# Last block's final normalisation shared between VectorE, ScalarE and GpSimd, with the stores and semaphores that go with it

A Trainium2 kernel in raw Bass, reviewed for correctness before it was run.

## The reference

~~~python
import math
import jax, jax.numpy as jnp
from jax import lax
import numpy as np
D_MODEL = 1024
BATCH = 1
SEQ = 2048
DEPTH = 1
DEC_BATCH = 1
DEC_SEQ = 32
PAST_LEN = 512
CHUNK = 64
N_META = 16
D_LRU = 1024
LRU_HEADS = 8
LRU_BLOCK = D_LRU // LRU_HEADS
LRU_C = 8.0
CONV_W = 4
D_POOL = 1024
POOL_WINDOWS = (2, 4, 8, 16)
POOL_GROUPS = len(POOL_WINDOWS)
POOL_GROUP = D_POOL // POOL_GROUPS
POOL_MAX = 16
D_FF = ((8 * D_MODEL // 3 + 255) // 256) * 256
D_IN = D_LRU + D_POOL + 2 * D_MODEL
EPS = 1e-6
kernel_name = 'hawk_pool_hybrid_stream_step'
def _rmsnorm(x, g):
    x32 = x.astype(jnp.float32)
    y = x32 * lax.rsqrt(jnp.mean(x32 * x32, axis=-1, keepdims=True) + EPS)
    return (y * g.astype(jnp.float32)).astype(x.dtype)
def _causal_conv(x, prev, w, b):
    T = x.shape[1]
    xe = jnp.concatenate([prev, x], axis=1)
    y = b + w[0] * xe[:, 0:T]
    for k in range(1, CONV_W):
        y = y + w[k] * xe[:, k:k + T]
    return y, xe[:, -(CONV_W - 1):]
def _lin_combine(left, right):
    a_l, b_l = left
    a_r, b_r = right
    return a_l * a_r, a_r * b_l + b_r
def _rg_lru(x, pos, h0, w_r, b_r, w_i, b_i, lam):
    B, T, C = x.shape
    xh = x.reshape(B, T, LRU_HEADS, LRU_BLOCK)
    r = jax.nn.sigmoid(jnp.einsum('bthi,hij->bthj', xh, w_r).reshape(B, T, C) + b_r)
    i = jax.nn.sigmoid(jnp.einsum('bthi,hij->bthj', xh, w_i).reshape(B, T, C) + b_i)
    log_a = LRU_C * r.astype(jnp.float32) * jax.nn.log_sigmoid(lam.astype(jnp.float32))
    a = jnp.exp(log_a)
    mult = jnp.sqrt(-jnp.expm1(2.0 * log_a))
    mult = jnp.where((pos == 0)[None, :, None], 1.0, mult)
    bt = mult * (i * x).astype(jnp.float32)
    bt = bt.at[:, 0].add(a[:, 0] * h0.astype(jnp.float32))
    _, h = lax.associative_scan(_lin_combine, (a, bt), axis=1)
    return h.astype(x.dtype), h[:, -1].astype(x.dtype)
def _pool_mix(x, pos, prev, w_g, scale):
    B, T, C = x.shape
    P = POOL_MAX - 1
    xe_raw = jnp.concatenate([prev, x], axis=1)
    xe = xe_raw.astype(jnp.float32)
    cs = jnp.cumsum(xe, axis=1)
    cs = jnp.concatenate([jnp.zeros_like(cs[:, :1]), cs], axis=1)
    outs = []
    for g, w in enumerate(POOL_WINDOWS):
        lo, hi = g * POOL_GROUP, (g + 1) * POOL_GROUP
        s = cs[:, P + 1:P + 1 + T, lo:hi] - cs[:, P + 1 - w:P + 1 - w + T, lo:hi]
        cnt = jnp.minimum(w, pos + 1).astype(jnp.float32)[None, :, None]
        outs.append(s / cnt)
    pooled = jnp.concatenate(outs, axis=-1)
    d = (pooled - xe[:, P:]).astype(x.dtype).reshape(B, T, POOL_GROUPS, POOL_GROUP)
    y = jnp.einsum('btgi,gij->btgj', d, w_g).reshape(B, T, C) * scale
    return y, xe_raw[:, -P:]
def _mixer(xn, pos, conv_prev, h0, pool_prev, w_in, conv_w, conv_b, w_r, b_r, w_i, b_i,
           lam, pool_w, pool_scale, w_br_a, w_br_b, w_out):
    proj = xn @ w_in
    x_a, x_b, g_a, g_b = jnp.split(proj, [D_LRU, D_LRU + D_POOL, D_LRU + D_POOL + D_MODEL], axis=-1)
    c_a, conv_state = _causal_conv(x_a, conv_prev, conv_w, conv_b)
    y_a, h_last = _rg_lru(c_a, pos, h0, w_r, b_r, w_i, b_i, lam)
    y_b, pool_state = _pool_mix(x_b, pos, pool_prev, pool_w, pool_scale)
    merged = jax.nn.sigmoid(g_a) * (y_a @ w_br_a) + jax.nn.sigmoid(g_b) * (y_b @ w_br_b)
    return merged @ w_out, conv_state, h_last, pool_state
def _swiglu(xn, w_gu, w_down):
    gu = xn @ w_gu
    g, u = jnp.split(gu, [D_FF], axis=-1)
    return (jax.nn.silu(g) * u) @ w_down
def setup_inputs(seed: int = 0) -> dict:
    key = jax.random.key(seed)
    ks = jax.random.split(key, 26)
    f32 = jnp.float32
    nrm = lambda k, s, sc: jax.random.normal(k, s, f32) * sc
    u = jax.random.uniform(ks[10], (DEPTH, D_LRU), f32, 0.9, 0.999)
    a_base = u ** (1.0 / LRU_C)
    lam = jnp.log(a_base) - jnp.log1p(-a_base)
    return {
        'x_prompt': nrm(ks[0], (BATCH, SEQ, D_MODEL), 1.0),
        'x_sample': nrm(ks[1], (DEC_BATCH, DEC_SEQ, D_MODEL), 1.0),
        'state_conv': nrm(ks[2], (DEPTH, DEC_BATCH, CONV_W - 1, D_LRU), 1.0),
        'state_lru': nrm(ks[3], (DEPTH, DEC_BATCH, D_LRU), 0.5),
        'state_pool': nrm(ks[4], (DEPTH, DEC_BATCH, POOL_MAX - 1, D_POOL), 1.0),
        'meta_tokens': nrm(ks[5], (N_META, D_MODEL), 1.0),
        'norm1_g': 1.0 + nrm(ks[6], (DEPTH, D_MODEL), 0.05),
        'w_in': nrm(ks[7], (DEPTH, D_MODEL, D_IN), D_MODEL ** -0.5),
        'conv_w': nrm(ks[8], (DEPTH, CONV_W, D_LRU), CONV_W ** -0.5),
        'conv_b': nrm(ks[9], (DEPTH, D_LRU), 0.01),
        'lam': lam,
        'w_r': nrm(ks[11], (DEPTH, LRU_HEADS, LRU_BLOCK, LRU_BLOCK), LRU_BLOCK ** -0.5),
        'b_r': nrm(ks[12], (DEPTH, D_LRU), 0.01),
        'w_i': nrm(ks[13], (DEPTH, LRU_HEADS, LRU_BLOCK, LRU_BLOCK), LRU_BLOCK ** -0.5),
        'b_i': nrm(ks[14], (DEPTH, D_LRU), 0.01),
        'pool_w': nrm(ks[15], (DEPTH, POOL_GROUPS, POOL_GROUP, POOL_GROUP), POOL_GROUP ** -0.5),
        'pool_scale': 1.0 + nrm(ks[16], (DEPTH, D_POOL), 0.05),
        'w_br_a': nrm(ks[17], (DEPTH, D_LRU, D_MODEL), D_LRU ** -0.5),
        'w_br_b': nrm(ks[18], (DEPTH, D_POOL, D_MODEL), D_POOL ** -0.5),
        'w_out': nrm(ks[19], (DEPTH, D_MODEL, D_MODEL), D_MODEL ** -0.5),
        'norm2_g': 1.0 + nrm(ks[20], (DEPTH, D_MODEL), 0.05),
        'w_gu': nrm(ks[21], (DEPTH, D_MODEL, 2 * D_FF), D_MODEL ** -0.5),
        'w_down': nrm(ks[22], (DEPTH, D_FF, D_MODEL), D_FF ** -0.5),
        'final_g': 1.0 + nrm(ks[23], (D_MODEL,), 0.05),
    }
def reference(x_prompt, x_sample, state_conv, state_lru, state_pool, meta_tokens,
              norm1_g, w_in, conv_w, conv_b, lam, w_r, b_r, w_i, b_i, pool_w, pool_scale,
              w_br_a, w_br_b, w_out, norm2_g, w_gu, w_down, final_g):
    B = x_prompt.shape[0]
    meta = jnp.broadcast_to(meta_tokens[None].astype(x_prompt.dtype), (B, N_META, D_MODEL))
    xp = jnp.concatenate([meta, x_prompt], axis=1)
    xs = x_sample
    Tp, Ts = xp.shape[1], xs.shape[1]
    pos_p = jnp.arange(Tp, dtype=jnp.int32)
    pos_s = PAST_LEN + jnp.arange(Ts, dtype=jnp.int32)
    zconv = jnp.zeros((B, CONV_W - 1, D_LRU), xp.dtype)
    zh = jnp.zeros((B, D_LRU), xp.dtype)
    zpool = jnp.zeros((B, POOL_MAX - 1, D_POOL), xp.dtype)
    cp_l, hp_l, pp_l, cs_l, hs_l, ps_l = [], [], [], [], [], []
    for l in range(DEPTH):
        lw = (w_in[l], conv_w[l], conv_b[l], w_r[l], b_r[l], w_i[l], b_i[l], lam[l],
              pool_w[l], pool_scale[l], w_br_a[l], w_br_b[l], w_out[l])
        mp, c_p, h_p, p_p = _mixer(_rmsnorm(xp, norm1_g[l]), pos_p, zconv, zh, zpool, *lw)
        ms, c_s, h_s, p_s = _mixer(_rmsnorm(xs, norm1_g[l]), pos_s, state_conv[l], state_lru[l],
                                   state_pool[l], *lw)
        xp = xp + mp
        xs = xs + ms
        xp = xp + _swiglu(_rmsnorm(xp, norm2_g[l]), w_gu[l], w_down[l])
        xs = xs + _swiglu(_rmsnorm(xs, norm2_g[l]), w_gu[l], w_down[l])
        cp_l.append(c_p); hp_l.append(h_p); pp_l.append(p_p)
        cs_l.append(c_s); hs_l.append(h_s); ps_l.append(p_s)
    y_prompt = _rmsnorm(xp, final_g)[:, N_META:]
    y_sample = _rmsnorm(xs, final_g)
    return (y_prompt, y_sample, jnp.stack(cp_l), jnp.stack(hp_l), jnp.stack(pp_l),
            jnp.stack(cs_l), jnp.stack(hs_l), jnp.stack(ps_l))
_drawn_inputs = setup_inputs
def setup_inputs(seed=0):
    import zlib
    import numpy as np
    out = dict(_drawn_inputs(seed))
    spreads = {}
    factors = {'b_r': 24.251, 'b_i': 8.0}
    for name, (base, spread) in spreads.items():
        noise = np.random.default_rng([zlib.crc32(name.encode()), seed]).standard_normal(out[name].shape)
        drawn = base * np.exp(spread * noise) if base else spread * noise
        out[name] = __import__('jax').numpy.asarray(drawn.astype(out[name].dtype))
    for name, factor in factors.items():
        out[name] = (out[name] * factor).astype(out[name].dtype)
    return out
~~~

## The kernel before

This version passed the check below.

Parts that the change does not touch are left out, as marked.

~~~python
import numpy as np
import concourse.bass as bass
from concourse import mybir
from contextlib import ExitStack
P = 128
D = 1024
KT = D // P
SEQ, META, DEC = 2048, 16, 32
NB = 5
SB = 2
PT = (432, 416, 384, 416, 416)
BW = (432, 416, 416, 416, 416)
LO = (META, 0, 0, 0, 0)
OFF = (0, 432, 848, 1264, 1680)
COLS = 2096
W = 432
LW = 416
CH, PH = 3, 15
WINDOWS = (2, 4, 8, 16)
TW = PH + W
FF = 2816
PART = (0, 128, 256, LW - P)
FT = FF // P
PAIRS = FT // 2
EPS = 1e-6
LRU_C = 8.0
RING = 4
RAW = 3
G1, CW0, CB, BR, BI, LAM, PSC, G2, GF = 0, 1, 5, 6, 7, 8, 9, 10, 11
NCST = 12
S_CP, S_CS, S_HP, S_HS, S_PP, S_PS, NST = 0, 3, 6, 7, 8, 23, 38
LATE = ((), (), (), (0, 1), (3,), (4,), (5,), (6,))
THEN = ((), (), (), (2,), (), (), (), ())
QUAD = ((0, 1, 2), (3, 4, 5))
GA = ((1, 2, 3), (4, 5, 6, 7))
GBP = ((0,), (1, 2), (3,), (4, 5))
# ... lines 37 to 73 left out
ORDER = [name for b in range(NB) for name in pe_order(b)]
JOB = {name: n for n, name in enumerate(ORDER)}
# ... lines 76 to 85 left out
SLOTS = slot_order()
SLOT = {name: n for n, name in enumerate(SLOTS)}
NS = len(SLOTS)
STORED = [name for name in SLOTS if name[1] == 1 and name[0] != "b"] + [("w", 0, j) for j in range(KT)]
RAWS = {(s, i): n for n, (s, _, i) in enumerate(STORED)}
NSIDE = 4 * NB + 4
# ... lines 92 to 114 left out
def build(nc, dx, dwm, dws, dcst, dfix, dst0, dy, dst, fused):
    f32 = mybir.dt.float32
    f32r = mybir.dt.float32r
    ALU = mybir.AluOpType
    ACT = mybir.ActivationFunctionType
    MUL, ADD, SUB = ALU.mult, ALU.add, ALU.subtract
    ctx = ExitStack()
    with ctx:
        def sb(name, shape, dt=f32):
            return ctx.enter_context(nc.sbuf_tensor(name, shape, dt))
        def sem(name):
            return ctx.enter_context(nc.semaphore(name))
# ... lines 127 to 145 left out
        ps = ctx.enter_context(nc.psum_tensor("ps", [P, 8, 512], f32))
        consts_in, tables_in = sem("consts_in"), sem("tables_in")
        x_next, y_kept = [sem(f"x_next{k}") for k in range(KT)], sem("y_kept")
        x_in = [sem(f"x_in{k}") for k in range(KT)]
        raw_in, sraw_in = [sem(f"raw_in{q}") for q in range(RAW)], [sem("sraw_in0"), sem("sraw_in1")]
        w_hi, w_lo, s_hi, s_lo = sem("w_hi"), sem("w_lo"), sem("s_hi"), sem("s_lo")
        y_stored, state_stored = sem("y_stored"), sem("state_stored")
        setup = sem("setup")
        lam_exp, lam_chain, lam_done = sem("lam_exp"), sem("lam_chain"), sem("lam_done")
        ready = sem("ready")
        drained = [sem(f"drained{q}") for q in range(8)]
        sum_hi, sum_lo = sem("sum_hi"), sem("sum_lo")
        sq_done, sq_summed, rstd_done = sem("sq_done"), sem("sq_summed"), [sem(f"rstd_done{q}") for q in range(3)]
        c_base = sem("c_base")
        fused_saved = [sem(f"fused_saved{q}") for q in range(6)]
        xr_done, xn_hi, xn_lo = sem("xr_done"), sem("xn_hi"), sem("xn_lo")
        xa_t, xa_hist, xa_saved, tap, c_hi, c_lo = (sem(n) for n in ("xa_t", "xa_hist", "xa_saved", "tap", "c_hi", "c_lo"))
        tanh_done, a_done, ix_done, a2_done, q_done, mult_done = (sem(n) for n in (
            "tanh_done", "a_done", "ix_done", "a2_done", "q_done", "mult_done"))
        pos0, bt_done, scanned, h_saved, ya_hi, ya_lo = (sem(n) for n in ("pos0", "bt_done", "scanned", "h_saved", "ya_hi", "ya_lo"))
        sig_a, sig_b = sem("sig_a"), sem("sig_b")
        xb_t, xb_hist, xb_saved, wsum, wfix, d_done, d_hi, d_lo = (sem(n) for n in (
            "xb_t", "xb_hist", "xb_saved", "wsum", "wfix", "d_done", "d_hi", "d_lo"))
        merged, m_hi, m_lo = sem("merged"), sem("m_hi"), sem("m_lo")
        x1_hi, x1_lo = sem("x1_hi"), sem("x1_lo")
        silu, sr_done, h_hi, h_lo = sem("silu"), sem("sr_done"), sem("h_hi"), sem("h_lo")
        y_done = sem("y_done")
        last_r = rstd[2][:, 0:16].rearrange("p (q c) -> p q c", q=2)
        eye, last_d = gb[:, 0, 0:P], tmp[:].rearrange("p k c -> p (k c)")[:, 4 * TW:4 * TW + 4 * P]
        eye_in = sem("eye_in")
        last_sum, last_root, last_rstd, last_diag = (sem(n) for n in ("last_sum", "last_root", "last_rstd", "last_diag"))
        block = ctx.enter_context(nc.Block())
        def bank(name):
            return ps[:, JOB[name] % 8, :]
        def chunk(q):
            return main[:].rearrange("p k c -> p (k c)")[:, 512 * (q % 6):512 * (q % 6) + 512]
        def part(j, v):
            if j < 2:
                return tmp[:, 4 * j + v, 0:W]
            n = 4 * (j - 2) + v
            return main[:].rearrange("p k c -> p (k c)")[:, W * n:W * n + W] if n < 7 else sq[:, 0, :]
        def drain(name):
            return drained[JOB[name] % 8], JOB[name] // 8 + 1
        def plain(kind, b):
            return (kind, b) in (("n1", 0), ("n3", NB - 1))
        def sum_parts(kind, b):
            if kind == "n1":
                return xhi[:, 7, 0:BW[b]], xlo[:, 7, 0:BW[b]]
            return hhi[:, 0, :], hlo[:, 0, :]
        def sum_index(kind, b):
            return sq_index(kind, b, 0) // 8 - 1
        def sq_index(kind, b, m):
            at = {"n1": 0 if b == 0 else 16 + 24 * (b - 1), "n2": 8 + 24 * b, "n3": 24 + 24 * b - (8 if b == NB - 1 else 0)}
            return at[kind] + m
        @block.sync
        def _(sp):
            def raw(n):
                if n >= RAW:
                    sp.wait_ge(w_lo, n - RAW + 1)
                s, b, i = SLOTS[n]
                if s == "b":
                    if b == i == 0:
                        for q in range(6):
                            sp.wait_ge(fused_saved[q], 16 * (3 if q < 4 else 2))
                    sp.dma_start(wraw[:, n % RAW, :], fused[i]).then_inc(raw_in[n % RAW], 16)
                else:
                    sp.dma_start(wraw[:, n % RAW, :], dwm[RAWS[(s, i)]]).then_inc(raw_in[n % RAW], 16)
            def save_fused(q):
                sp.wait_ge(*drain(("w", 0, q)))
                g, it, mh = q // 4, q // 2 % 2, q % 2
                k = 2 * g + it
                sp.dma_start(fused[4 * mh:4 * mh + 4, :, k * P:(k + 1) * P].rearrange("m p c -> p m c"),
                             chunk(q).rearrange("p (m c) -> p m c", m=4)).then_inc(fused_saved[q % 6], 16)
            def side_raw(v):
                if v >= 2:
                    sp.wait_ge(s_lo, v - 1)
                sp.dma_start(sraw[:, v % 2, :], dws[4 + v if v < 4 else v % 4]).then_inc(sraw_in[v % 2], 16)
            sp.dma_start(cst[:], dcst).then_inc(consts_in, 16)
            sp.dma_start(xres[:, 0, :], dx[0, :, 0:W]).then_inc(x_in[0], 16)
            for k in (2, 4, 6):
                sp.dma_start(xres[:, k, :], dx[k, :, 0:W]).then_inc(x_in[k], 16)
            raw(1)
            raw(2)
            for q in range(2):
                side_raw(q)
            for dst_, src_ in ((fix, dfix[:, 0:64]), (state, dst0)):
                sp.dma_start(dst_[:], src_).then_inc(tables_in, 16)
            sides = side_before()
            for n in range(RAW, NS):
                for v in sides.get(n, ()):
                    if v < NSIDE:
                        side_raw(v)
                for g in range(4):
                    if n == SLOT[("w", 0, 2 * g + 1)] + 4 + RAW:
                        for q in range(4 * g, 4 * g + 4):
                            save_fused(q)
                raw(n)
            sp.wait_ge(merged, NB * KT)
            sp.dma_start(eye, dfix[:, 64:64 + P]).then_inc(eye_in, 16)
            sp.wait_ge(h_saved, upto(NB, 0, 1, 2))
            sp.wait_ge(xb_saved, upto(NB, 0, 1, 2))
            sp.wait_ge(xa_saved, upto(NB, 0, 1, 2))
            sp.dma_start(dst, state[:]).then_inc(state_stored, 16)
            for m in range(1, KT, 2):
                sp.wait_ge(y_done, 8 * (NB - 1) + m + 1)
                sp.dma_start(dy[m, :, (NB - 1) * LW:], main[:, m, :]).then_inc(y_stored, 16)
            sp.wait_ge(state_stored, 16)
            sp.wait_ge(y_kept, 16 * KT * (NB - 1))
            sp.wait_ge(y_stored, 16 * KT)
        @block.gpsimd
        def _(pool):
            chain = [3]
            pool.wait_ge(lam_chain, 3)
            def link(ins):
                chain[0] += 1
                ins.then_inc(lam_chain, 1)
                pool.wait_ge(lam_chain, chain[0])
            lam = cst[:, LAM, :]
            link(nc.gpsimd.tensor_tensor(lac[:, 3, :], lac[:, 3, :], lac[:, 4, :], MUL))
            link(nc.gpsimd.tensor_tensor(lac[:, 4, :], lac[:, 3, :], lac[:, 3, :], MUL))
            link(nc.gpsimd.tensor_scalar(lac[:, 5, :], lac[:, 4, :], 1.0 / 17, None, MUL))
            for q in (15, 13, 11, 9, 7, 5, 3):
                link(nc.gpsimd.tensor_scalar(lac[:, 5, :], lac[:, 5, :], 1.0 / q, None, ADD))
                link(nc.gpsimd.tensor_tensor(lac[:, 5, :], lac[:, 5, :], lac[:, 4, :], MUL))
            link(nc.gpsimd.tensor_scalar(lac[:, 5, :], lac[:, 5, :], 1.0, None, ADD))
            link(nc.gpsimd.tensor_tensor(lac[:, 5, :], lac[:, 5, :], lac[:, 3, :], MUL))
            link(nc.gpsimd.tensor_scalar(lac[:, 6, :], lam, 0.0, None, ALU.min))
            link(nc.gpsimd.tensor_scalar(lac[:, 5, :], lac[:, 5, :], -2.0, None, MUL))
            link(nc.gpsimd.tensor_tensor(lac[:, 5, :], lac[:, 5, :], lac[:, 6, :], ADD))
            link(nc.gpsimd.tensor_scalar(lac[:, 0, :], lac[:, 5, :], LRU_C, None, MUL))
            nc.gpsimd.tensor_scalar(lac[:, 1, :], lac[:, 5, :], -LRU_C, None, MUL).then_inc(lam_done, 1)
            def conv_parts(b):
                return [(0, PT[b], S_CP)] + ([(PT[b] + CH, DEC, S_CS)] if b == SB else [])
            def conv_history(b, h):
                if h >= 3:
                    pool.wait_ge(tap, upto(b, h - 2, 3, 6))
                elif b:
                    pool.wait_ge(d_done, b * KT)
                if b:
                    pool.wait_ge(xa_saved, upto(b, 0, 1, 2))
                for o, n, s in conv_parts(b):
                    nc.gpsimd.tensor_copy(tbuf[:, h % 3, o:o + CH], state[:, h, s:s + CH]).then_inc(xa_hist, 1)
            def conv_save(b, h):
                pool.wait_ge(xa_hist, upto(b, h + 1, 1, 2))
                if b:
                    pool.wait_ge(xa_t, upto(b, h + 1, 1, 2) - KT)
                else:
                    pool.wait_ge(*drain(("xa", b, h)))
                for o, n, s in conv_parts(b):
                    nc.gpsimd.tensor_copy(state[:, h, s:s + CH], tbuf[:, h % 3, o + n:o + n + CH]).then_inc(xa_saved, 1)
            def conv_copies(b):
                for h in range(KT + 1):
                    if h < KT:
                        conv_history(b, h)
                    if h:
                        conv_save(b, h - 1)
            pool.wait_ge(tables_in, 32)
            for b in range(NB - 1):
                conv_copies(b)
                if b:
                    for m in range(KT):
                        pool.wait_ge(y_done, (b - 1) * KT + m + 1)
                        pool.dma_start(dy[m, :, (b - 1) * LW:b * LW], main[:, m, :]).then_inc(y_kept, 16)
                for m in range(KT):
                    pool.wait_ge(*drain(("o", b, m)))
                    pool.dma_start(xres[:, m, 0:BW[b + 1]], dx[m, :, OFF[b + 1]:OFF[b + 1] + BW[b + 1]]).then_inc(x_next[m], 16)
            conv_copies(NB - 1)
            for m in range(KT):
                pool.wait_ge(y_done, (NB - 2) * KT + m + 1)
                pool.dma_start(dy[m, :, (NB - 2) * LW:(NB - 1) * LW], main[:, m, :]).then_inc(y_kept, 16)
        @block.tensor
        def _(pe):
            def weights(n):
                pe.wait_ge(w_lo, n + 1)
                return wring[:, n % RING, 0, :], wring[:, n % RING, 1, :]
            def side(v):
                pe.wait_ge(s_lo, v + 1)
                return sring[:, v % 2, 0, :], sring[:, v % 2, 1, :]
            def free(name):
                n = JOB[name]
                if n >= 8:
                    pe.wait_ge(drained[n % 8], n // 8)
            def product(out, wh, wl, c, xh, xl, first, last):
                for q, (wt, x) in enumerate(((wh, xh), (wh, xl), (wl, xh))):
                    mm = nc.tensor.matmul(out, wt[:, c * P:(c + 1) * P], x, start=(first and q == 0), stop=(last and q == 2))
                return mm
            def full(name, xh, xl, before=()):
                s, b, i = name
                wh, wl = weights(SLOT[name])
                free(name)
                cols = slice(0, BW[b]) if s in ("xa", "xb") else live(b)
                out = bank(name)[:, 0:cols.stop - cols.start]
                for k in range(KT):
                    for sm, v in dict(before).get(k, ()):
                        pe.wait_ge(sm, v)
                    mm = product(out, wh, wl, k, xh[:, k, cols], xl[:, k, cols], k == 0, k == KT - 1)
                mm.then_inc(ready, 1)
            def column_sum(name, kind, b):
# ... lines 344 to 381 left out
            def fuse(g):
                ph, pl = side(g)
                (ah, al), (bh, bl) = weights(SLOT[("w", 0, 2 * g)]), weights(SLOT[("w", 0, 2 * g + 1)])
                for q in range(4):
                    name, half = ("w", 0, 4 * g + q), slice(512 * (q % 2), 512 * (q % 2) + 512)
                    free(name)
                    product(bank(name), ph, pl, q // 2, ah[:, half], al[:, half], True, False)
                    product(bank(name), ph, pl, 2 + q // 2, bh[:, half], bl[:, half], False, True).then_inc(ready, 1)
            def down(b, i):
                h = b * FT + 2 * i
# ... lines 392 to 456 left out
        def _(act):
            A = nc.scalar.activation
            def done(name):
                act.wait_ge(ready, JOB[name] + 1)
            def split_hi(n):
# ... lines 462 to 464 left out
                s, _, i = SLOTS[n]
                A(wring[:, n % RING, 0, :], wraw[:, n % RAW, :], ACT.Copy, scale=cst[:, PSC, i:i + 1] if s == "w" else 1.0).then_inc(w_hi, 1)
            def split_side(v):
                act.wait_ge(sraw_in[v % 2], 16 * (v // 2 + 1))
                if v >= 2:
                    act.wait_ge(ready, side_end(v - 2))
                A(sring[:, v % 2, 0, :], sraw[:, v % 2, :], ACT.Copy).then_inc(s_hi, 1)
            def ahead(b, s, i):
                n = SLOT[(s, b, i)] + RING
# ... lines 474 to 477 left out
            def store_y(b, m):
                act.wait_ge(y_done, b * KT + m + 1)
                act.dma_start(dy[m, :, b * LW:(b + 1) * LW], main[:, m, :]).then_inc(y_stored, 16)
            def square(kind, b, m, x):
                n = sq_index(kind, b, m)
# ... lines 483 to 485 left out
            def sum_part(kind, b):
                act.wait_ge(sq_summed, sq_index(kind, b, 7) + 1)
                A(sum_parts(kind, b)[0], tot[:, 0:BW[b] if kind == "n1" else LW], ACT.Copy).then_inc(sum_hi, 1)
            def root(name, q):
                b = name[1]
                done(name)
                width = LW if q else BW[b]
                A(rstd[q][:, 0:width], bank(name)[:, 0:width], ACT.Sqrt, bias=epsc[:, 0:1], scale=1.0 / D).then_inc(drained[JOB[name] % 8], 1)
            def normed(b, k):
                act.wait_ge(xr_done, (b - 1) * KT + k + 1)
                A(xhi[:, k, 0:BW[b]], tmp[:, 4 + k % 2, 0:BW[b]], ACT.Copy, scale=cst[:, G1, k:k + 1]).then_inc(xn_hi, 1)
            def conv_in(b, h):
                name, t, pt = ("xa", b, h), tbuf[:, h % 3, :], PT[b]
                if b == 0:
                    act.wait_ge(*drain(name))
                    A(gb[:, h, :], t[:, CH:CH + pt], ACT.Identity, bias=cst[:, CB, h:h + 1],
                      scale=cst[:, CW0 + 3, h:h + 1]).then_inc(c_base, 1)
                    return
                done(name)
# ... lines 505 to 507 left out
                out = bank(name)
                A(t[:, CH:CH + pt], out[:, 0:pt], ACT.Copy).then_inc(xa_t, 1)
                if b == SB:
                    A(t[:, 2 * CH + pt:2 * CH + pt + DEC], out[:, pt:pt + DEC], ACT.Copy).then_inc(xa_t, 1)
                A(gb[:, h, 0:BW[b]], out[:, 0:BW[b]], ACT.Identity, bias=cst[:, CB, h:h + 1],
                  scale=cst[:, CW0 + 3, h:h + 1]).then_inc(drained[JOB[name] % 8], 1)
            def conv_out(b, h):
                act.wait_ge(tap, upto(b, h + 1, 3, 6))
                A(yhi[:, h, 0:BW[b]], gb[:, h, 0:BW[b]], ACT.Copy).then_inc(c_hi, 1)
            def sigmoid(name, out, made):
                b, k = name[1:]
# ... lines 519 to 522 left out
                done(name)
                A(out[:, name[2], 0:LW], bank(name)[:, 0:LW], ACT.Sigmoid).then_inc(drained[JOB[name] % 8], 1)
            def heads(b, p):
                bw = BW[b]
                for j in range(2):
# ... lines 528 to 530 left out
                    done(("gr", b, h))
                    A(tmp[:, 4 * j, 0:bw], bank(("gr", b, h))[:, 0:bw], ACT.Sigmoid, bias=cst[:, BR, h:h + 1]).then_inc(drained[JOB[("gr", b, h)] % 8], 1)
                    done(("gi", b, h))
                    A(tmp[:, 4 * j + 1, 0:bw], bank(("gi", b, h))[:, 0:bw], ACT.Sigmoid, bias=cst[:, BI, h:h + 1]).then_inc(drained[JOB[("gi", b, h)] % 8], 1)
# ... lines 535 to 549 left out
                for j in range(2):
                    h = 2 * p + j
                    act.wait_ge(scanned, upto(b, h + 1, 1, 2))
                    A(yhi[:, h, 0:bw], tmp[:, 4 * j, 0:bw], ACT.Copy).then_inc(ya_hi, 1)
            def fused_ahead(g):
                ahead(0, "w", 2 * g)
                ahead(0, "w", 2 * g + 1)
                split_side(g + 2)
            def fused_out(g):
                for q in range(4 * g, 4 * g + 4):
                    done(("w", 0, q))
                    if q >= 6:
                        act.wait_ge(fused_saved[q % 6], 16 * (q // 6))
                    A(chunk(q), bank(("w", 0, q)), ACT.Copy).then_inc(drained[JOB[("w", 0, q)] % 8], 1)
            def quad(q):
                for j in range(4):
# ... lines 566 to 571 left out
                    for v, s, c in ((0, "gr", BR), (1, "gi", BI)):
                        done((s, 0, h))
                        A(part(j, v), bank((s, 0, h))[:, 0:W], ACT.Sigmoid, bias=cst[:, c, h:h + 1]).then_inc(drained[JOB[(s, 0, h)] % 8], 1)
                if q == 0:
                    conv_out(0, 7)
                    ahead(0, "ga", 0)
                for j in range(4):
                    h = 4 * q + j
                    act.wait_ge(*drain(("gr", 0, h)))
                    A(part(j, 3), part(j, 0), ACT.Tanh, scale=lac[:, 1, h:h + 1]).then_inc(tanh_done, 1)
                    A(part(j, 2), part(j, 0), ACT.Exp, scale=lac[:, 0, h:h + 1]).then_inc(a_done, 1)
                    if j == 1:
                        if q:
# ... lines 585 to 596 left out
                for j in range(4):
                    h = 4 * q + j
                    act.wait_ge(scanned, h + 1)
                    A(yhi[:, h, 0:W], part(j, 0), ACT.Copy).then_inc(ya_hi, 1)
                    if j == 0:
                        ahead(0, "ga", 6 if q else 3)
# ... lines 603 to 614 left out
            def window_in(b, k):
# ... lines 616 to 624 left out
                if b == SB:
                    A(t[:, PH:PH + pt], out[:, 0:pt], ACT.Copy).then_inc(xb_t, 1)
                    A(t[:, 2 * PH + pt:2 * PH + pt + DEC], out[:, pt:pt + DEC], ACT.Copy).then_inc(drained[JOB[name] % 8], 1)
                else:
                    A(t[:, PH:PH + pt], out[:, 0:pt], ACT.Copy).then_inc(drained[JOB[name] % 8], 1)
            def window_out(b, k):
                pt, d = PT[b], tmp[:, 4 * (k % 2) + 2, :]
                act.wait_ge(d_done, b * KT + k + 1)
                A(yhi[:, k, 0:pt], d[:, PH:PH + pt], ACT.Copy).then_inc(d_hi, 1)
                if b == SB:
                    A(yhi[:, k, pt:pt + DEC], d[:, 2 * PH + pt:2 * PH + pt + DEC], ACT.Copy).then_inc(d_hi, 1)
            def hidden(b, f):
                n = b * FT + f + 1
# ... lines 638 to 641 left out
                act.wait_ge(*drain(("u", b, f)))
                A(hhi[:, f % 4, 0:LW], tmp[:, 2 + f % 2, 0:LW], ACT.Copy).then_inc(h_hi, 1)
                ahead(b, "u", f)
            act.dma_start(wraw[:, 0, :], dwm[0]).then_inc(raw_in[0], 16)
# ... lines 646 to 650 left out
            act.wait_ge(lam_exp, 1)
            A(lac[:, 3, :], lac[:, 2, :], ACT.Exp, scale=-1.0).then_inc(lam_exp, 1)
            for k in range(KT):
                act.wait_ge(x_in[k], 16)
                A(xhi[:, k, :], xres[:, k, :], ACT.Copy, scale=cst[:, G1, k:k + 1]).then_inc(xn_hi, 1)
                if k == 0:
                    split_hi(0)
# ... lines 658 to 665 left out
            for b in range(NB):
# ... lines 667 to 729 left out
                for m in range(KT):
                    act.wait_ge(merged, n8 + m + 1)
                    A(xhi[:, m, live(b)], ga[:, m, :], ACT.Copy).then_inc(m_hi, 1)
                    ahead(b, "b", m)
                for m in range(KT):
                    act.wait_ge(*drain(("o", b, m)))
                    A(yhi[:, m, live(b)], main[:, m, :], ACT.Copy, scale=cst[:, G2, m:m + 1]).then_inc(x1_hi, 1)
                    square("n2", b, m, main[:, m, :])
                    ahead(b, "o", m)
                sum_part("n2", b)
                ahead(b, "g", 0)
                root(("n2", b, 0), 1)
                for i in range(PAIRS + 1):
                    if i < PAIRS:
                        hidden(b, 2 * i)
                        hidden(b, 2 * i + 1)
                    if i:
                        ahead(b, "d", 2 * i - 2)
                        ahead(b, "d", 2 * i - 1)
                    if i == 2 and not last:
                        for k in range(KT):
                            act.wait_ge(x_next[k], 16 * (b + 1))
                            square("n1", b + 1, k, xres[:, k, 0:BW[b + 1]])
                        sum_part("n1", b + 1)
                    if i == 4 and not last:
                        root(("n1", b + 1, 0), 0)
                    if i in (5, 6) and not last:
                        for k in range(4):
                            normed(b + 1, 4 * (i - 5) + k)
                if last:
                    A(warm[:], epsc[:], ACT.Sqrt)
                for m in range(KT):
                    act.wait_ge(*drain(("dn", b, (PAIRS - 1) * KT + m)))
                    square("n3", b, m, main[:, m, :])
            act.wait_ge(last_sum, 1)
            A(last_r[:, 0, :], bank(("n3", NB - 1, 0))[:, 0:8], ACT.Sqrt, bias=epsc[:, 0:1], scale=1.0 / D).then_inc(last_root, 1)
            for m in range(0, KT, 2):
                store_y(NB - 1, m)
        @block.vector
        def _(dve):
            V = nc.vector
            def done(name):
                dve.wait_ge(ready, JOB[name] + 1)
            def square_sum(kind, b, m):
                n = sq_index(kind, b, m)
                width = BW[b] if kind == "n1" else LW
                dve.wait_ge(sq_done, n + 1)
                if m == 0:
                    V.tensor_copy(tot[:, 0:width], sq[:, n % 2, 0:width]).then_inc(sq_summed, 1)
                else:
                    dve.wait_ge(sq_summed, n)
                    V.tensor_tensor(tot[:, 0:width], tot[:, 0:width], sq[:, n % 2, 0:width], ADD).then_inc(sq_summed, 1)
            def sum_rest(kind, b):
                hi, lo = sum_parts(kind, b)
                dve.wait_ge(sum_hi, sum_index(kind, b) + 1)
                V.tensor_tensor(lo, tot[:, 0:BW[b] if kind == "n1" else LW], hi.bitcast(f32), SUB).then_inc(sum_lo, 1)
            def invert(name, q):
                b = name[1]
                width = LW if q else BW[b]
                dve.wait_ge(*drain(name))
                V.reciprocal(rstd[q][:, 0:width], rstd[q][:, 0:width]).then_inc(rstd_done[q], 1)
                dve.wait_ge(rstd_done[q], b + 1)
            def normalize(b, first, count):
                bw = BW[b]
                for k in range(first, first + count + 1):
                    if k < first + count:
                        if k >= 2:
                            dve.wait_ge(xn_lo, b * KT + k - 1)
                        V.tensor_tensor(tmp[:, 4 + k % 2, 0:bw], xres[:, k, 0:bw], rstd[0][:, 0:bw], MUL).then_inc(xr_done, 1)
                    if k > first:
                        m = k - 1
# ... lines 801 to 803 left out
            def conv_drain(h):
# ... lines 805 to 808 left out
                done(name)
                V.tensor_tensor(t[:, CH:CH + pt], bank(name)[:, 0:pt], rstd[0][:, 0:pt], MUL).then_inc(drained[JOB[name] % 8], 1)
            def conv(b, h):
                bw, pt, t = BW[b], PT[b], tbuf[:, h % 3, :]
# ... lines 813 to 831 left out
            def finish(b, m):
                V.scalar_tensor_tensor(main[:, m, :], main[:, m, :], cst[:, GF, m:m + 1], rstd[2][:, 0:LW], MUL, MUL).then_inc(y_done, 1)
            def heads(b, p):
                bw, pt = BW[b], PT[b]
# ... lines 836 to 933 left out
            def window(b, k):
# ... lines 935 to 942 left out
                if b == 0:
                    name = ("xb", 0, k)
                    done(name)
                    V.tensor_tensor(t[:, PH:PH + pt], bank(name)[:, 0:pt], rstd[0][:, 0:pt], MUL).then_inc(drained[JOB[name] % 8], 1)
                dve.wait_ge(*drain(("xb", b, k)))
                if b == SB:
# ... lines 949 to 972 left out
            def gate(name, out):
                k = name[2]
                done(name)
                if out is gb:
                    dve.wait_ge(ix_done, k + 1)
                V.tensor_tensor(out[:, k, 0:LW], bank(name)[:, 0:LW], rstd[0][:, live(0)], MUL).then_inc(drained[JOB[name] % 8], 1)
            def hidden(b, f):
                n = b * FT + f + 1
# ... lines 981 to 983 left out
                done(("g", b, f))
                V.tensor_tensor(t, bank(("g", b, f))[:, 0:LW], rstd[1][:, 0:LW], MUL).then_inc(drained[JOB[("g", b, f)] % 8], 1)
                ahead(b, "u", f)
                dve.wait_ge(silu, n)
                V.tensor_tensor(t, t, rstd[1][:, 0:LW], MUL).then_inc(sr_done, 1)
                dve.wait_ge(sr_done, n)
                done(("u", b, f))
                V.tensor_tensor(h, bank(("u", b, f))[:, 0:LW], t, MUL).then_inc(drained[JOB[("u", b, f)] % 8], 1)
                dve.wait_ge(h_hi, n)
                V.tensor_tensor(hlo[:, f % 4, 0:LW], h, hhi[:, f % 4, 0:LW].bitcast(f32), SUB).then_inc(h_lo, 1)
            def add_down(b, i, m):
# ... lines 995 to 997 left out
                done(name)
                V.tensor_tensor(main[:, m, :], bank(name)[:, 0:LW], main[:, m, :], ADD).then_inc(drained[JOB[name] % 8], 1)
            def split_lo(n):
                dve.wait_ge(w_hi, n + 1)
# ... lines 1002 to 1025 left out
            for k in range(KT):
                dve.wait_ge(xn_hi, k + 1)
                V.scalar_tensor_tensor(xlo[:, k, :], xres[:, k, :], cst[:, G1, k:k + 1], xhi[:, k, :].bitcast(f32), MUL, SUB).then_inc(xn_lo, 1)
                if k == 0:
                    split_lo(0)
# ... lines 1031 to 1040 left out
            for b in range(NB):
# ... lines 1042 to 1078 left out
                for m in range(KT):
# ... lines 1080 to 1084 left out
                    else:
                        dve.wait_ge(sig_a, m + 1)
                    V.tensor_tensor(ga[:, m, :], bank(name)[:, 0:LW], ga[:, m, :], MUL).then_inc(drained[JOB[name] % 8], 1)
                    if b and m == 0:
                        invert(("n3", b - 1, 0), 2)
# ... lines 1090 to 1101 left out
                for m in range(KT):
# ... lines 1103 to 1107 left out
                    else:
                        dve.wait_ge(sig_b, m + 1)
                    V.tensor_tensor(tmp[:, 3 + 4 * (m % 2), 0:LW], bank(name)[:, 0:LW], gb[:, m, 0:LW], MUL).then_inc(drained[JOB[name] % 8], 1)
                    dve.wait_ge(*drain(name))
                    V.tensor_tensor(ga[:, m, :], ga[:, m, :], tmp[:, 3 + 4 * (m % 2), 0:LW], ADD).then_inc(merged, 1)
# ... lines 1113 to 1119 left out
                for m in range(KT):
                    name = ("o", b, m)
                    ahead(b, "o", m)
                    done(name)
                    V.tensor_tensor(main[:, m, :], bank(name)[:, 0:LW], xres[:, m, live(b)], ADD).then_inc(drained[JOB[name] % 8], 1)
                    dve.wait_ge(x1_hi, n8 + m + 1)
                    V.scalar_tensor_tensor(ylo[:, m, live(b)], main[:, m, :], cst[:, G2, m:m + 1],
# ... lines 1127 to 1131 left out
                for i in range(PAIRS + 1):
                    if i < PAIRS:
                        hidden(b, 2 * i)
                        hidden(b, 2 * i + 1)
                    if i == PAIRS:
                        for m in range(KT):
                            add_down(b, i - 1, m)
                            if m:
                                square_sum("n3", b, m - 1)
                        if not last:
                            square_sum("n3", b, 7)
                    elif i:
                        for m in range(KT):
                            add_down(b, i - 1, m)
                    if i == 2 and not last:
                        for k in range(KT):
                            square_sum("n1", b + 1, k)
                        sum_rest("n1", b + 1)
                    if i == 4 and not last:
                        invert(("n1", b + 1, 0), 0)
                    if i in (5, 6) and not last:
                        normalize(b + 1, 4 * (i - 5), 4)
            dve.wait_ge(eye_in, 16)
            dve.wait_ge(last_root, 1)
            V.reciprocal(last_r[:, 1, :], last_r[:, 0, :]).then_inc(last_rstd, 1)
            dve.wait_ge(last_rstd, 1)
            for q in range(4):
                V.tensor_scalar(last_d[:, q * P:(q + 1) * P], eye, last_r[:, 1, 2 * q:2 * q + 1], None, MUL).then_inc(last_diag, 1)
            done(("n3", NB - 1, 0))
            for m in range(KT):
                V.scalar_tensor_tensor(main[:, m, :], main[:, m, :], cst[:, GF, m:m + 1], bank(("n3", NB - 1, 0))[:, 0:LW], MUL, MUL).then_inc(y_done, 1)
def kernel(x_prompt, x_sample, state_conv, state_lru, state_pool, meta_tokens, norm1_g, w_in, conv_w, conv_b,
           lam, w_r, b_r, w_i, b_i, pool_w, pool_scale, w_br_a, w_br_b, w_out, norm2_g, w_gu, w_down, final_g):
    import concourse.bacc as _bacc
    from concourse.bass_utils import run_bass_kernel_spmd as _run
    A = np.asarray
    f32 = mybir.dt.float32
    prompt = np.concatenate([A(meta_tokens), A(x_prompt)[0]], axis=0)
    cut = sum(PT[:SB + 1])
    dx = np.concatenate([prompt[:cut], A(x_sample)[0], prompt[cut:]], axis=0).reshape(COLS, KT, P).transpose(1, 2, 0)
    def columns(w, c0, n):
        w = A(w)[:, c0:c0 + n * P]
        return w.reshape(KT, P, n, P).transpose(2, 1, 0, 3).reshape(n, P, KT * P)
    w_in, w_gu = A(w_in)[0], A(w_gu)[0]
    down = A(w_down)[0].reshape(PAIRS, 2, P, 2, 4, P).transpose(0, 3, 2, 4, 1, 5).reshape(FT, P, KT * P)
    by = {"xa": columns(w_in, 0, KT), "xb": columns(w_in, D, KT), "ga": columns(w_in, 2 * D, KT), "gb": columns(w_in, 3 * D, KT),
          "a": columns(A(w_br_a)[0], 0, KT), "o": columns(A(w_out)[0], 0, KT),
          "g": columns(w_gu, 0, FT), "u": columns(w_gu, FF, FT), "d": down}
    by["w"] = A(w_br_b)[0].reshape(KT, P, D)
    dwm = np.stack([by[s][i] for s, _, i in STORED])
    ri = np.concatenate([A(w_r)[0], A(w_i)[0]], axis=2).reshape(4, 2, P, 2 * P).transpose(0, 2, 1, 3).reshape(4, P, 4 * P)
    pw = A(pool_w)[0].reshape(4, 2, P, 2, P).transpose(0, 4, 3, 1, 2).reshape(4, P, 4 * P)
    dws = np.concatenate([ri, pw], axis=0)
    rows = [A(norm1_g), A(conv_w)[0], A(conv_b), A(b_r), A(b_i), A(lam), A(pool_scale), A(norm2_g), A(final_g)[None]]
    dcst = np.concatenate(rows, axis=0).reshape(NCST, KT, P).transpose(2, 0, 1)
    fix = np.concatenate([np.ones((P, 64)), np.eye(P)], axis=1).astype(np.float32)
    for g, w in enumerate(WINDOWS):
# ... lines 1189 to 1197 left out
    ins = [nc.dram_tensor(k, v.shape, f32, kind="ExternalInput").ap() for k, v in arrays.items()]
    dy = nc.dram_tensor("dy", (KT, P, NB * LW), f32, kind="ExternalOutput").ap()
    dst = nc.dram_tensor("dst", (P, KT, NST), f32, kind="ExternalOutput").ap()
    fused = nc.dram_tensor("fused", (KT, P, D), f32, kind="Internal").ap()
# ... lines 1202 to 1214 left out
~~~

## The change

The final scaling of the last block was eight VectorE instructions in a row at the kernel's tail. This version leaves rows 0 to 5 on VectorE and moves rows 6 and 7 to GpSimd. ScalarE multiplies those two rows by the final gain while the inverse root is still being spread, then copies the spread factor from PSUM into `rstd[1]`, because GpSimd cannot read PSUM. GpSimd does the last multiply, and the two stores wait on its new semaphore.

~~~diff
--- before.py
+++ after.py
@@ -171,9 +171,9 @@
         silu, sr_done, h_hi, h_lo = sem("silu"), sem("sr_done"), sem("h_hi"), sem("h_lo")
         y_done = sem("y_done")
         last_r = rstd[2][:, 0:16].rearrange("p (q c) -> p q c", q=2)
         eye, last_d = gb[:, 0, 0:P], tmp[:].rearrange("p k c -> p (k c)")[:, 4 * TW:4 * TW + 4 * P]
-        eye_in = sem("eye_in")
+        eye_in, scaled, factor, y_pool = (sem(n) for n in ("eye_in", "scaled", "factor", "y_pool"))
         last_sum, last_root, last_rstd, last_diag = (sem(n) for n in ("last_sum", "last_root", "last_rstd", "last_diag"))
         block = ctx.enter_context(nc.Block())
         def bank(name):
             return ps[:, JOB[name] % 8, :]
@@ -246,9 +246,12 @@
             sp.wait_ge(xb_saved, upto(NB, 0, 1, 2))
             sp.wait_ge(xa_saved, upto(NB, 0, 1, 2))
             sp.dma_start(dst, state[:]).then_inc(state_stored, 16)
             for m in range(1, KT, 2):
-                sp.wait_ge(y_done, 8 * (NB - 1) + m + 1)
+                if m == 7:
+                    sp.wait_ge(y_pool, 2)
+                else:
+                    sp.wait_ge(y_done, 8 * (NB - 1) + m + 1)
                 sp.dma_start(dy[m, :, (NB - 1) * LW:], main[:, m, :]).then_inc(y_stored, 16)
             sp.wait_ge(state_stored, 16)
             sp.wait_ge(y_kept, 16 * KT * (NB - 1))
             sp.wait_ge(y_stored, 16 * KT)
@@ -312,8 +315,12 @@
             conv_copies(NB - 1)
             for m in range(KT):
                 pool.wait_ge(y_done, (NB - 2) * KT + m + 1)
                 pool.dma_start(dy[m, :, (NB - 2) * LW:(NB - 1) * LW], main[:, m, :]).then_inc(y_kept, 16)
+            pool.wait_ge(scaled, 2)
+            pool.wait_ge(factor, 1)
+            for m in (6, 7):
+                nc.gpsimd.tensor_tensor(main[:, m, :], main[:, m, :], rstd[1][:, 0:LW], MUL).then_inc(y_pool, 1)
         @block.tensor
         def _(pe):
             def weights(n):
                 pe.wait_ge(w_lo, n + 1)
@@ -762,10 +769,16 @@
                     act.wait_ge(*drain(("dn", b, (PAIRS - 1) * KT + m)))
                     square("n3", b, m, main[:, m, :])
             act.wait_ge(last_sum, 1)
             A(last_r[:, 0, :], bank(("n3", NB - 1, 0))[:, 0:8], ACT.Sqrt, bias=epsc[:, 0:1], scale=1.0 / D).then_inc(last_root, 1)
-            for m in range(0, KT, 2):
+            for m in (6, 7):
+                A(main[:, m, :], main[:, m, :], ACT.Copy, scale=cst[:, GF, m:m + 1]).then_inc(scaled, 1)
+            done(("n3", NB - 1, 0))
+            A(rstd[1][:, 0:LW], bank(("n3", NB - 1, 0))[:, 0:LW], ACT.Copy).then_inc(factor, 1)
+            for m in (0, 2, 4):
                 store_y(NB - 1, m)
+            act.wait_ge(y_pool, 1)
+            act.dma_start(dy[6, :, (NB - 1) * LW:], main[:, 6, :]).then_inc(y_stored, 16)
         @block.vector
         def _(dve):
             V = nc.vector
             def done(name):
@@ -1157,9 +1170,9 @@
             dve.wait_ge(last_rstd, 1)
             for q in range(4):
                 V.tensor_scalar(last_d[:, q * P:(q + 1) * P], eye, last_r[:, 1, 2 * q:2 * q + 1], None, MUL).then_inc(last_diag, 1)
             done(("n3", NB - 1, 0))
-            for m in range(KT):
+            for m in range(6):
                 V.scalar_tensor_tensor(main[:, m, :], main[:, m, :], cst[:, GF, m:m + 1], bank(("n3", NB - 1, 0))[:, 0:LW], MUL, MUL).then_inc(y_done, 1)
 def kernel(x_prompt, x_sample, state_conv, state_lru, state_pool, meta_tokens, norm1_g, w_in, conv_w, conv_b,
            lam, w_r, b_r, w_i, b_i, pool_w, pool_scale, w_br_a, w_br_b, w_out, norm2_g, w_gu, w_down, final_g):
     import concourse.bacc as _bacc
~~~

## The check

The check is the build for the chip, then a run in the instruction-level simulator with its race detector on. The run must end, and the outputs must be finite and agree with the reference within bounds. The ways it can end:

A. it passes
B. a data race: two accesses to the same memory (SBUF, PSUM or DRAM) that nothing orders, a PSUM bank conflict among them
C. a semaphore race: a wait that different increments can meet, or an increment or clear that is not ordered with a wait and can change what the wait sees
D. deadlock or hang: instructions wait on each other for ever, whether the build finds the cycle, the simulator stops, or the run times out
E. NaN or inf turns up in an output or on the way
F. wrong values: finite, but they differ from the reference by more than the check allows
G. a read of memory that was never written or still holds another tile's data, or an access out of bounds
H. the build refuses the kernel: no space, an operand or instruction that the hardware rules do not allow, or a check of the builder such as low-precision accumulation
I. the chip stops the program with an error

## The review, before the run

**PSUM bank of `("n3", NB - 1, 0)`: the place to trust least.** PE writes it and raises `ready`. VectorE waits `done(("n3", NB - 1, 0))` and reads `bank(("n3", NB - 1, 0))[:, 0:LW]` in six `scalar_tensor_tensor` instructions. ScalarE now waits for the same `ready` value and runs `A(rstd[1][:, 0:LW], bank(("n3", NB - 1, 0))[:, 0:LW], ACT.Copy)`.

Nothing orders these two readers. `factor` goes only to GpSimd, and VectorE never waits for it. ScalarE does not wait for `y_done` until `store_y`, which comes after the copy.

By the skill's cycle figures the VectorE loop takes about 6 × (120 + 416)/0.96 ns, or 3.3 µs. The ScalarE copy takes about (172 + 416)/1.2 ns, or 0.5 µs. Both are released by one increment, and ScalarE's two gain copies take roughly 1 µs while the diagonal is built, so the copy falls inside the loop.

The Trainium skill's PSUM page says that two different engines on one bank and quadrant at once collide, a ScalarE read against a VectorE read included. The bytes are only read, so an ordinary byte-level race test would stay silent. A bank-conflict test would not. Elsewhere in the visible code each bank has one evacuating engine (ScalarE for `gr` and `gi`; VectorE for `g`, `u`, `o` and `dn`). This change breaks that pattern.

**`main[:, 6:8, :]`.** VectorE's `add_down` writes them. ScalarE waits `drain(("dn", ...))` before `square`, so the later gain copy sees finished rows. The in-place write follows `square`'s read through the sum chain and `act.wait_ge(last_sum, 1)`. GpSimd waits `scaled` ≥ 2, which matches the two increments. VectorE's loop is now `range(6)`, so it does not touch these rows. Safe.

**`rstd[1]`.** Its last readers are VectorE's `hidden(NB - 1, ...)` multiplies. ScalarE overwrites it only after `ready` for n3. PE needs `last_diag` for that, and `last_diag` follows those multiplies in VectorE's order; ScalarE's waits on `drain(("u", ...))` order them too. GpSimd reads after `factor` ≥ 1. `last_r` lies in `rstd[2]`, so there is no alias. Safe.

**Previous output still leaving `main`.** The GpSimd-issued stores of block NB-2 read `main` before the last block's output projection overwrites it. That ordering belongs to the unchanged code; the new writes come later still.

**Counts.** `y_done` now ends at 32 + 6 = 38. ScalarE waits for 33, 35 and 37, and sync for 34, 36 and 38. `y_pool` ends at 2; ScalarE waits for 1 before row 6 and sync for 2 before row 7. Both increments come from one engine in order, so value 1 means row 6. `y_stored` gets four stores from each queue, 8 × 16 = 128, equal to `16 * KT`. `y_kept` is unchanged at 512.

**Deadlock.** ScalarE raises `last_root` before it waits for n3's `ready`. VectorE needs `last_root` and `eye_in`, and PE needs `last_diag`. GpSimd then needs `scaled` and `factor`, both raised before ScalarE waits for `y_pool`. There is no cycle.

**Operands and space.** GpSimd sees only SBUF operands. `ACT.Copy` with a per-partition scale and `ACT.Copy` out of PSUM are both used already. Three more semaphores bring the listed total to about 106, under the 256 on the core, of which some are reserved. The `[P, 416]` shapes agree.

**Numerics.** The product is still row × gain × inverse root in fp32, with only the place of intermediate rounding changed. The factor columns are the ones VectorE already read, so no unwritten data enters.

SBUF ordering, counts and values close. The open point is the unordered pair of readers on one PSUM bank; the forecast rests on the detector treating read against read as a conflict, as the chip does.

A 0.37, B 0.55, C 0.02, D 0.01, E 0.01, F 0.01, G 0.01, H 0.01, I 0.01

Forecast: B

## The result

The version failed with a data race.

~~~text
PsumBankConflict: PSUM bank conflict (core 0): Activation READ(ps) and the earlier DVE READ(ps) both use PSUM bank 2, partitions 0-31, and nothing orders them: the earlier instruction is DVE instruction #2841 and engine Activation is only synchronized with DVE instructions through #2835. Two engines may not access one 2048-byte PSUM bank within the same 32-partition quadrant at the same time, reads included and whether or not their bytes overlap (here partitions 0-127 on DVE and 0-127 on Activation): the bank is one single-ported RAM per partition and the hardware does not arbitrate. On trn2 the NEFF runs to completion and NRT reports TRAINIUM_NC_ERROR_TYPE_PSUM_COLLISION (NRT_EXEC_COMPLETED_WITH_ERR, code 1004), a colliding read can return corrupted data and a colliding Activation or DVE write is mostly dropped; measured for every pairing of a PE write, an Activation read or write and a DVE read or write in one block, clean across quadrants and across banks. Order the two with a semaphore wait, or put them on different banks. (neuron-cc's scheduler fences such pairs, in a pass concourse does not run; Tile serializes the accesses to each PSUM bank.)
Prior Instruction I-29048 : DVE TensorScalarPtr out=[dt.float32@main_set+2080:[[3328, 128], [1, 416]]] in=[dt.float32@main_set+2080:[[3328, 128], [1, 416]], dt.float32@cst_set+93:[[96, 128], [1, 1]], dt.float32@ps_set+1024:[[4096, 128], [1, 416]]] op0=AluOpType.mult reverse0=False op1=AluOpType.mult reverse1=False apply_transpose=False is_tensor_scalar_addr=False is_scalar_tensor_tensor=True is_tensor_tensor_scan=False negate_second_output=False  update:S[y_done]++1
Current Instruction I-23052 : ACT Activation wait:S[ready]>=1051 out=[dt.float32@rstd_n2_set:[[416, 128], [1, 416]]] in=[dt.float32@ps_set+1024:[[4096, 128], [1, 416]], 0, 1, 0] func=ActivationFunctionType.Copy  update:S[factor]++1
~~~

## The repair

A later version passed the same check. Against the failing version:

~~~diff
--- before.py
+++ after.py
@@ -166,19 +166,19 @@
         sig_a, sig_b = sem("sig_a"), sem("sig_b")
         xb_t, xb_hist, xb_saved, wsum, wfix, d_done, d_hi, d_lo = (sem(n) for n in (
             "xb_t", "xb_hist", "xb_saved", "wsum", "wfix", "d_done", "d_hi", "d_lo"))
         merged, m_hi, m_lo = sem("merged"), sem("m_hi"), sem("m_lo")
         x1_hi, x1_lo = sem("x1_hi"), sem("x1_lo")
         silu, sr_done, h_hi, h_lo = sem("silu"), sem("sr_done"), sem("h_hi"), sem("h_lo")
         y_done = sem("y_done")
         last_r = rstd[2][:, 0:16].rearrange("p (q c) -> p q c", q=2)
         eye, last_d = gb[:, 0, 0:P], tmp[:].rearrange("p k c -> p (k c)")[:, 4 * TW:4 * TW + 4 * P]
-        eye_in, scaled, factor, y_pool = (sem(n) for n in ("eye_in", "scaled", "factor", "y_pool"))
+        eye_in, scaled = sem("eye_in"), sem("scaled")
         last_sum, last_root, last_rstd, last_diag = (sem(n) for n in ("last_sum", "last_root", "last_rstd", "last_diag"))
         block = ctx.enter_context(nc.Block())
         def bank(name):
             return ps[:, JOB[name] % 8, :]
         def chunk(q):
             return main[:].rearrange("p k c -> p (k c)")[:, 512 * (q % 6):512 * (q % 6) + 512]
         def part(j, v):
             if j < 2:
                 return tmp[:, 4 * j + v, 0:W]
@@ -241,22 +241,19 @@
                             save_fused(q)
                 raw(n)
             sp.wait_ge(merged, NB * KT)
             sp.dma_start(eye, dfix[:, 64:64 + P]).then_inc(eye_in, 16)
             sp.wait_ge(h_saved, upto(NB, 0, 1, 2))
             sp.wait_ge(xb_saved, upto(NB, 0, 1, 2))
             sp.wait_ge(xa_saved, upto(NB, 0, 1, 2))
             sp.dma_start(dst, state[:]).then_inc(state_stored, 16)
             for m in range(1, KT, 2):
-                if m == 7:
-                    sp.wait_ge(y_pool, 2)
-                else:
-                    sp.wait_ge(y_done, 8 * (NB - 1) + m + 1)
+                sp.wait_ge(y_done, 8 * (NB - 1) + m + 1)
                 sp.dma_start(dy[m, :, (NB - 1) * LW:], main[:, m, :]).then_inc(y_stored, 16)
             sp.wait_ge(state_stored, 16)
             sp.wait_ge(y_kept, 16 * KT * (NB - 1))
             sp.wait_ge(y_stored, 16 * KT)
         @block.gpsimd
         def _(pool):
             chain = [3]
             pool.wait_ge(lam_chain, 3)
             def link(ins):
@@ -310,22 +307,18 @@
                         pool.wait_ge(y_done, (b - 1) * KT + m + 1)
                         pool.dma_start(dy[m, :, (b - 1) * LW:b * LW], main[:, m, :]).then_inc(y_kept, 16)
                 for m in range(KT):
                     pool.wait_ge(*drain(("o", b, m)))
                     pool.dma_start(xres[:, m, 0:BW[b + 1]], dx[m, :, OFF[b + 1]:OFF[b + 1] + BW[b + 1]]).then_inc(x_next[m], 16)
             conv_copies(NB - 1)
             for m in range(KT):
                 pool.wait_ge(y_done, (NB - 2) * KT + m + 1)
                 pool.dma_start(dy[m, :, (NB - 2) * LW:(NB - 1) * LW], main[:, m, :]).then_inc(y_kept, 16)
-            pool.wait_ge(scaled, 2)
-            pool.wait_ge(factor, 1)
-            for m in (6, 7):
-                nc.gpsimd.tensor_tensor(main[:, m, :], main[:, m, :], rstd[1][:, 0:LW], MUL).then_inc(y_pool, 1)
         @block.tensor
         def _(pe):
             def weights(n):
                 pe.wait_ge(w_lo, n + 1)
                 return wring[:, n % RING, 0, :], wring[:, n % RING, 1, :]
             def side(v):
                 pe.wait_ge(s_lo, v + 1)
                 return sring[:, v % 2, 0, :], sring[:, v % 2, 1, :]
             def free(name):
@@ -764,26 +757,22 @@
                         for k in range(4):
                             normed(b + 1, 4 * (i - 5) + k)
                 if last:
                     A(warm[:], epsc[:], ACT.Sqrt)
                 for m in range(KT):
                     act.wait_ge(*drain(("dn", b, (PAIRS - 1) * KT + m)))
                     square("n3", b, m, main[:, m, :])
             act.wait_ge(last_sum, 1)
             A(last_r[:, 0, :], bank(("n3", NB - 1, 0))[:, 0:8], ACT.Sqrt, bias=epsc[:, 0:1], scale=1.0 / D).then_inc(last_root, 1)
-            for m in (6, 7):
+            for m in range(KT):
                 A(main[:, m, :], main[:, m, :], ACT.Copy, scale=cst[:, GF, m:m + 1]).then_inc(scaled, 1)
-            done(("n3", NB - 1, 0))
-            A(rstd[1][:, 0:LW], bank(("n3", NB - 1, 0))[:, 0:LW], ACT.Copy).then_inc(factor, 1)
-            for m in (0, 2, 4):
+            for m in range(0, KT, 2):
                 store_y(NB - 1, m)
-            act.wait_ge(y_pool, 1)
-            act.dma_start(dy[6, :, (NB - 1) * LW:], main[:, 6, :]).then_inc(y_stored, 16)
         @block.vector
         def _(dve):
             V = nc.vector
             def done(name):
                 dve.wait_ge(ready, JOB[name] + 1)
             def square_sum(kind, b, m):
                 n = sq_index(kind, b, m)
                 width = BW[b] if kind == "n1" else LW
                 dve.wait_ge(sq_done, n + 1)
@@ -1165,20 +1154,22 @@
                     if i in (5, 6) and not last:
                         normalize(b + 1, 4 * (i - 5), 4)
             dve.wait_ge(eye_in, 16)
             dve.wait_ge(last_root, 1)
             V.reciprocal(last_r[:, 1, :], last_r[:, 0, :]).then_inc(last_rstd, 1)
             dve.wait_ge(last_rstd, 1)
             for q in range(4):
                 V.tensor_scalar(last_d[:, q * P:(q + 1) * P], eye, last_r[:, 1, 2 * q:2 * q + 1], None, MUL).then_inc(last_diag, 1)
             done(("n3", NB - 1, 0))
-            for m in range(6):
-                V.scalar_tensor_tensor(main[:, m, :], main[:, m, :], cst[:, GF, m:m + 1], bank(("n3", NB - 1, 0))[:, 0:LW], MUL, MUL).then_inc(y_done, 1)
+            factor = bank(("n3", NB - 1, 0))[:, 0:LW].unsqueeze(1).to_broadcast([P, 2, LW])
+            for m in range(0, KT, 2):
+                dve.wait_ge(scaled, m + 2)
+                V.tensor_tensor(main[:, m:m + 2, :], main[:, m:m + 2, :], factor, MUL).then_inc(y_done, 2)
 def kernel(x_prompt, x_sample, state_conv, state_lru, state_pool, meta_tokens, norm1_g, w_in, conv_w, conv_b,
            lam, w_r, b_r, w_i, b_i, pool_w, pool_scale, w_br_a, w_br_b, w_out, norm2_g, w_gu, w_down, final_g):
     import concourse.bacc as _bacc
     from concourse.bass_utils import run_bass_kernel_spmd as _run
     A = np.asarray
     f32 = mybir.dt.float32
     prompt = np.concatenate([A(meta_tokens), A(x_prompt)[0]], axis=0)
     cut = sum(PT[:SB + 1])
     dx = np.concatenate([prompt[:cut], A(x_sample)[0], prompt[cut:]], axis=0).reshape(COLS, KT, P).transpose(1, 2, 0)
~~~

## Which parts matter

Each of these was run through the same check:

- only the part of the repair at lines 250 to 253 (from `if m == 7:`) of the failing version: failed with a data race, as before
- only the part of the repair at lines 319 to 322 (from `pool.wait_ge(scaled, 2)`) of the failing version: failed with a data race, as before
- only the part of the repair at lines 773 to 780 (from `for m in (6, 7):`) of the failing version: failed with a data race ("RaceCondition: Single-core race (core 0) / READ(main) without proper synchronization with prior op WRITE(main) which is Activation instruction #1688, but this READ is only synchronized with Activation instructions through #1687. / Prior Instruction I-23049 : ACT Activation out=[dt.float32@main_set:[[3328, 128], [1, 416]]] in=[dt.float32@main_set:[[3328, 128], [1, 416]], 0, dt.float32@cst_set+88:[[96, 128], [1, 1]], 0] func=ActivationFunctionType.Copy  update:S[scaled]++1")
- only the part of the repair at lines 1174 to 1175 (from `for m in range(6):`) of the failing version: failed with a data race ("PsumBankConflict: PSUM bank conflict (core 0): DVE READ(ps) and the earlier Activation READ(ps) both use PSUM bank 2, partitions 0-31, and nothing orders them: the earlier instruction is Activation instruction #1690 and engine DVE is only synchronized with Activation instructions through #1689. Two engines may not access one 2048-byte PSUM bank within the same 32-partition quadrant at the same time, reads included and whether or not their bytes overlap (here partitions 0-127 on Activation and 0-127 on DVE): the bank is one single-ported RAM per partition")
- the repair without its part at lines 175 to 175 (from `eye_in, scaled, factor, y_pool = (sem(n) for n in ("eye_in", "scaled",`) of the failing version: passed the check
- the repair without its part at lines 1174 to 1175 (from `for m in range(6):`) of the failing version: failed with a data race ("RaceCondition: Single-core race (core 0) / READ(main) without proper synchronization with prior op WRITE(main) which is Activation instruction #1688, but this READ is only synchronized with Activation instructions through #1687. / Prior Instruction I-23045 : ACT Activation out=[dt.float32@main_set:[[3328, 128], [1, 416]]] in=[dt.float32@main_set:[[3328, 128], [1, 416]], 0, dt.float32@cst_set+88:[[96, 128], [1, 1]], 0] func=ActivationFunctionType.Copy  update:S[scaled]++1")

## Why

**The fault.** Two engines read one PSUM bank and nothing orders them. VectorE runs `for m in range(6):` with `bank(("n3", NB - 1, 0))[:, 0:LW]` as an operand. ScalarE runs `A(rstd[1][:, 0:LW], bank(("n3", NB - 1, 0))[:, 0:LW], ACT.Copy).then_inc(factor, 1)`. Each is preceded by its own `done(("n3", NB - 1, 0))`, so one value of `ready` releases both. `factor` goes only to GpSimd. ScalarE waits for this loop's `y_done` only in `store_y`, after the copy.

**The message in numbers.** The wait is `S[ready]>=1051`, so the job number is 1050, and 1050 % 8 = 2, the bank reported. The offset `ps_set+1024` is 2 × 512, the same bank. The earlier VectorE instruction writes `main_set+2080`, and 2080 = 5 × 416, so it is the trip m = 5, #2841. Counting back, m = 0 is #2836. "Synchronized … through #2835" therefore ends just before the loop. That fits the fourth `tensor_scalar`, whose `last_diag` would reach ScalarE through PE and `ready`; the PE lines are left out, so this link is inferred.

**What the repair does.** Lines 773 to 780 delete the `factor` copy, so ScalarE no longer reads this bank beside VectorE. ScalarE now applies the final gain to all eight rows instead. Its remaining read of the bank, the `Sqrt` over `[:, 0:8]`, comes before `last_root`, for which VectorE waits.

Lines 1174 to 1175 become necessary with that change. With lines 773 to 780 alone the run failed on `main`. The unordered write is ScalarE's gain copy of row 0 (`main_set` at offset 0, `cst_set+88` = 11 × 8), #1688, while the reader was ordered only through #1687. The repair without 1174 to 1175 failed the same way. The new loop adds `dve.wait_ge(scaled, m + 2)`, multiplies only by the factor and covers all eight rows.

Lines 1174 to 1175 alone do not help. `scaled` ≥ 2 orders VectorE through #1689, the second gain copy, and the `factor` copy is #1690. The same two readers conflict, this time with ScalarE's read the earlier one.

**The other lines.** Removing the GpSimd multiply (319 to 322) alone, or changing sync's wait (250 to 253) alone, failed as before. Neither touches the bank. They belong to undoing the handover: with `factor` and `y_pool` no longer raised, their waits could not be met (reasoned, not run). Line 175 has nothing to do with the fault, since the repair passed without it.

The counts close: four increments of 2 take `y_done` from 32 to 40.

**Cure or silence.** It is a cure, because the second concurrent reader is gone. The price is the GpSimd share of the work: VectorE again multiplies every row, two rows per instruction. A smaller change that keeps the GpSimd path is `dve.wait_ge(factor, 1)` before VectorE's loop, which orders ScalarE's read first. Not run.

**Not settled.** No run isolates lines 773 to 780 together with 1174 to 1175. No run shows whether the failing version's values would have been right.

## On a chip

It can do harm on a chip. The Trainium skill's PSUM page reports that a ScalarE read and a VectorE read of one bank and quadrant at the same time raise `PSUM_COLLISION` (status 1004) and mostly return wrong data, which here would reach `rstd[1]` or the rows of `main`. The code makes overlap likely, since one `ready` value releases both engines, but no chip run is shown.

## The review in hindsight

The review was right. The deciding step was to set VectorE's loop beside ScalarE's new copy and ask which semaphore joins them: "Nothing orders these two readers. `factor` goes only to GpSimd, and VectorE never waits for it." It then treated read against read as a conflict, which the message confirms.

One real gap is the sentence "This change breaks that pattern.", after the claim that elsewhere each bank has "one evacuating engine". The n3 bank already had a ScalarE reader in the accepted version: the `Sqrt` over `bank(("n3", NB - 1, 0))[:, 0:8]`. It was safe because VectorE waits for `last_root` before its loop. Of ScalarE's two reads the review listed only the new copy. Naming the old read would have sharpened the point: a second reader is allowed when a semaphore lies between the two, and `factor` was not carried to VectorE.

The chance of 0.37 for a pass rested on doubt about whether the detector counts two reads. The PSUM page gives no such exemption.

## What to carry to other kernels

When work moves from one engine to another, list every engine that reads the PSUM bank involved and find the semaphore that puts one reader after the other. Two waits on the same producer order each reader after the producer, not against each other. The Trainium skill's PSUM page counts two reads by different engines in one bank and quadrant at the same time as a collision, so "both only read" closes nothing. When a repair gives an engine more rows to write in place, give the next reader of those rows a wait as well; here the repair without the lines that add that wait failed on `main`.
